# A change to a kernel

A Trainium2 kernel in Tile. Each change is traced through the code before it is run; then its result is given, and at the end why.

## The inputs

From the reference program:

~~~python
D_MODEL = 1024
BATCH = 1
SEQ = 1024
DEPTH = 1
DEC_BATCH = 1
DEC_SEQ = 1024
PAST_LEN = 128
BRANCH_W = D_MODEL // 2
N_BRANCH = 4
CONV_W = 4
NORM_EPS = 1e-6
LRU_W = BRANCH_W
LRU_BLOCKS = 4
LRU_BLOCK_W = LRU_W // LRU_BLOCKS
LRU_C = 8.0
GLA_HEADS = 4
GLA_DK = BRANCH_W // 2 // GLA_HEADS
GLA_DV = BRANCH_W // GLA_HEADS
GLA_RANK = 16
GLA_TAU = 16.0
GLA_CHUNK = 64
DN_HEADS = 4
DN_DK = BRANCH_W // DN_HEADS
DN_DV = BRANCH_W // DN_HEADS
DN_CHUNK = 64
S5_GROUP_W = 16
S5_GROUPS = BRANCH_W // S5_GROUP_W
S5_STATE = 64
IN_WIDTHS = (
    LRU_W, LRU_W,
    GLA_HEADS * GLA_DK, GLA_HEADS * GLA_DK, GLA_HEADS * GLA_DV, BRANCH_W, 2 * GLA_RANK,
    3 * BRANCH_W, BRANCH_W, 4 * DN_HEADS,
    BRANCH_W, BRANCH_W,
)
D_IN = sum(IN_WIDTHS)
kernel_name = 'hybrid_bidir_rglru_gla_gdn_s5'
_first_inputs = setup_inputs
_narrow_inputs = setup_inputs
~~~

The reference program's inputs, by name, type and shape:

~~~text
x_prompt: float32 [1, 1024, 1024]
x_sample: float32 [1, 1024, 1024]
norm_g: float32 [1, 1024]
w_in: float32 [1, 1024, 5680]
lru_conv_w: float32 [1, 4, 512]
lru_conv_b: float32 [1, 512]
lru_w_a: float32 [1, 2, 4, 128, 128]
lru_b_a: float32 [1, 2, 512]
lru_w_x: float32 [1, 2, 4, 128, 128]
lru_b_x: float32 [1, 2, 512]
lru_lambda: float32 [1, 2, 512]
gla_w_up: float32 [1, 2, 16, 256]
gla_b_up: float32 [1, 2, 256]
gla_norm_g: float32 [1, 128]
dn_conv_w: float32 [1, 4, 1536]
dn_a_log: float32 [1, 2, 4]
dn_dt_bias: float32 [1, 2, 4]
dn_norm_g: float32 [1, 128]
s5_lambda_re: float32 [1, 2, 32, 64]
s5_lambda_im: float32 [1, 2, 32, 64]
s5_log_dt: float32 [1, 2, 32]
s5_b_re: float32 [1, 2, 32, 64, 16]
s5_b_im: float32 [1, 2, 32, 64, 16]
s5_c_re: float32 [1, 2, 32, 16, 64]
s5_c_im: float32 [1, 2, 32, 16, 64]
s5_d: float32 [1, 512]
s5_w_glu: float32 [1, 512, 512]
s5_b_glu: float32 [1, 512]
w_branch: float32 [1, 4, 512, 1024]
w_merge_gate: float32 [1, 4, 1024, 1024]
b_merge_gate: float32 [1, 4, 1024]
w_out: float32 [1, 1024, 1024]
final_norm_g: float32 [1024]
~~~

## The kernel

This version passes the check below. Parts that the changes do not touch are left out, as marked.

~~~python
from contextlib import ExitStack
import concourse.bass as bass
import concourse.tile as tile
from concourse import mybir
from concourse._compat import with_exitstack
F32 = mybir.dt.float32
F32R = mybir.dt.float32r
I32 = mybir.dt.int32
AF = mybir.ActivationFunctionType
ALU = mybir.AluOpType
AX = mybir.AxisListType
PSUM = bass.MemoryType.PSUM
DRAM = bass.MemoryType.DRAM
D = 1024
T = 1024
W = 512
NT = T // 128
EPS = 1e-6
BIG = 1e30
LRU_X, LRU_G = 0, 512
GLA_Q, GLA_K, GLA_V, GLA_G, GLA_LR = 1024, 1280, 1536, 2048, 2560
DN_QKV, DN_G, DN_BA = 2592, 4128, 4640
S5_U, S5_G = 4656, 5168
# ... lines 24 to 29 stand in the diff
    def pool(name, bufs=1, space=None, stack=ctx, side=None):
        kw = {} if space is None else {"space": space}
        if side:
# ... lines 33 to 46 stand in the diff
                    self.at = (line[0], i)
# ... lines 48 to 55 stand in the diff
    ps = {}
    def banks(stack, **nb):
        ps["pool"] = pool(nm("psp"), 1, PSUM, stack)
        ps["nb"] = nb
    def bank(tag):
        return ps["pool"].tile([128, 512], F32, tag=tag, bufs=ps["nb"][tag], name=nm(tag))
    def weave(*gens):
        live = [[(x[2:] or (0.0,))[0], (1.0 - (x[2:] or (0.0,))[0]) / x[0], x[1]] for x in gens]
# ... lines 64 to 72 stand in the diff
                          reason="program order")
    def mm(*a, **kw):
        PE.matmul(*a, **kw)
    def transpose(*a):
        PE.transpose(*a)
    def act(out, in_, func, **kw):
        return S.activation(out=out, in_=in_, func=func, **kw)
    def tt(eng, out, a, b, op):
        eng.tensor_tensor(out, a, b, op)
    def ts(eng, out, a, s1, s2, o1, o2=None):
        if o2 is None:
            eng.tensor_scalar(out, a, s1, None, o1)
        else:
            eng.tensor_scalar(out, a, s1, s2, o1, o2)
    def stt(out, a, s, b, o1, o2):
        V.scalar_tensor_tensor(out, a, s, b, o1, o2)
# ... lines 89 to 91 left out
    HALVES = (slice(0, 512), slice(512, 1024))
    def nm(p):
        cnt[0] += 1
        return f"{p}{cnt[0]}"
# ... lines 96 to 144 left out
        for _ in range(3):
# ... lines 146 to 151 left out
        return tc.high_priority(offset=n)
    def split_tile(pl, size, srcs, n, tag="w", rb=2, hb=2, to=None):
        raw = pl.tile([128, size], F32, tag=tag + "raw", bufs=rb, name=nm("raw"))
        if to:
            hi, lo = to
# ... lines 157 to 166 stand in the diff
        per = min(kt, size // m)
        out = []
        for q in range(0, kt, per):
            def srcs(raw, q=q):
                yield (raw[:, :per * m].rearrange("p (k c) -> p k c", k=per),
                       src[(k0 + q) * 128:(k0 + q + per) * 128, c0:c0 + m].rearrange("(k p) c -> p k c", p=128))
            hi, lo = split_tile(pl, size, srcs, per * m, "w", rb, hb)
            for k in range(per):
                out.append((hi[:, k * m:(k + 1) * m], lo[:, k * m:(k + 1) * m]))
# ... lines 176 to 185 stand in the diff
    def mm3(out, ws, xs):
        run(mm3_steps(out, ws, xs))
    def put_y(y, s, n, b):
        dma(ysp[s, n, b * 128:(b + 1) * 128], y)
    w_in = A["w_in"][0]
# ... lines 191 to 197 left out
    qkv_d = dr.tile([8, 4, 128, T], F32, name="qkv_d")
    gat_d = dr.tile([8, 128, T], F32, name="gat_d")
# ... lines 200 to 206 left out
    def make_xn(s, st, bufs=1):
        xp = pool(f"xp{s}", bufs, stack=st)
        ss = xp.tile([128, NT], F32, name=f"ss{s}")
        xn = [xnp.tile([128, 2, T], F32R, tag=f"xn{k}", name=f"xn{s}_{k}") for k in range(8)]
        def gen():
            for g in range(2):
# ... lines 213 to 219 left out
                ms = xp.tile([128, 4], F32, tag="ms", name=nm("ms"))
# ... lines 221 to 224 left out
                for k in range(8):
# ... lines 226 to 229 left out
                    act(xn[k][:, 0, c], p, AF.Copy, scale=norm_g[:, k:k + 1])
                    stt(xn[k][:, 1, c], p, norm_g[:, k:k + 1], xn[k][:, 0, c].bitcast(F32),
                        ALU.mult, ALU.subtract)
                yield
        return xn, gen()
    def proj_steps(xn, wp, src, c0, m, evac, tag="pj"):
        ws = wcols(wp, src, 0, 8, c0, m)
        for hf, sl in enumerate(HALVES):
            p = bank(tag)
# ... lines 239 to 252 stand in the diff
                    mm(p[:, :256], a, b, start=(n == 0), stop=(n == 23))
                    n += 1
            with soon():
                evac(i, p[:, :256])
    def gate_steps(xn, wp, c0, out):
        def evac(hf, sl, p):
# ... lines 259 to 279 stand in the diff
        raw = pl_.tile([128, size], F32, tag="wraw", bufs=rb, name=nm("raw"))
        v = raw.rearrange("p (k c) -> p k c", k=8)
        for c0, n, col0 in ((0, 32, GLA_LR), (32, 16, DN_BA), (48, 16, DN_BA)):
# ... lines 283 to 291 left out
        for sl in HALVES:
            p = bank("pj")
            for k, w in enumerate(ws):
                if k:
                    mm(p[:48], w[:, 0:48], xn[k][:, 1, sl], start=False, stop=False)
                mm(p[:112], w, xn[k][:, 0, sl], start=(k == 0), stop=(k == 7))
                if k == 0:
                    mm(p[:48], w[:, 0:48], xn[k][:, 1, sl], start=False, stop=False)
# ... lines 300 to 306 stand in the diff
        pv = p[:, 0:384].rearrange("p (c x) -> p c x", c=8)
        z = pl.tile([128, 2, 2, 4, 8], F32, name=f"z{s}")
# ... lines 309 to 317 left out
        act(e, e, AF.Exp, scale=-1.0)
        lp = log1p_acc(pl, e, [128, 128], "z")
        lnb = pl.tile([128, 64], F32, name=f"lnb{s}")
        stt(lnb, zf[:, 0:64], 0.0, lp[:, 0:64], ALU.min, ALU.subtract)
# ... lines 322 to 327 stand in the diff
        gd = gf.rearrange("p (d x) -> p d x", d=2)
        ts(V, g[:, :, 0], gd, 196608.0, None, ALU.add)
        ts(V, g[:, :, 0], g[:, :, 0], 196608.0, None, ALU.subtract)
# ... lines 331 to 336 stand in the diff
        mm(pg[:, 64:128], t_lo, f2(g[:, 1]), start=True, stop=True)
        mm(pg[:, 128:256], ones, g.rearrange("p d x y -> p (d x y)"), start=True, stop=True)
        GG = pl.tile([128, 2, 2, 2, 32], F32, name=f"GG{s}")
        V.tensor_copy(GG.rearrange("p a d x y -> p (a d x y)"), pg[:, 0:256])
# ... lines 341 to 403 stand in the diff
            p = bank("cr")
            for c in range(4):
                transpose(p[:, c * 128:(c + 1) * 128], qs[:, g, c * 128:(c + 1) * 128], ident)
            i = act(LN[:, 0, g * 16:(g + 1) * 16].rearrange("p (r c) -> p r c", c=4),
                    p.rearrange("p (c r x) -> p r c x", c=4, x=32)[:, :, :, 0], AF.Ln, bias=eps_t)
        act(LN[:, 1], LN[:, 1], AF.Ln, bias=eps_t)
        last_ln[:] = [i]
    def dn_rows(s, pr, LN, pl):
        wt = lambda shape, tag: pl.tile(shape, F32, tag=tag, name=nm(tag))
# ... lines 413 to 450 left out
        pr.update(scl=scl, sch=sch, ex=ex)
# ... lines 452 to 455 left out
        wt = lambda shape, tag, bufs=None: pl.tile(shape, F32, tag=tag, name=nm(tag), bufs=bufs)
        slab = lambda: pl.tile([128, T], F32, tag="sl", bufs=8, name=nm("sl"))
# ... lines 458 to 519 left out
        of = lambda t_, b: t_[b * 64:b * 64 + 64, 0:256].rearrange("p (q x) -> p q x", q=4)
# ... lines 521 to 588 left out
        wt = lambda shape, tag, bufs=None: pl.tile(shape, F32, tag=tag, name=nm(tag), bufs=bufs)
        slab = lambda: pl.tile([128, T], F32, tag="sl", bufs=9, name=nm("sl"))
# ... lines 591 to 596 left out
        at, qd = [], []
# ... lines 598 to 615 left out
        for g4 in range(2):
# ... lines 617 to 625 left out
        X = []
# ... lines 627 to 684 left out
    def norm_out(pl, tag, ots, ng, sg, dst, sq, on, wait=1, wait2=0):
        wt = lambda shape, tag: pl.tile(shape, F32, tag=tag, name=nm(tag))
# ... lines 687 to 700 left out
        for g4 in range(2):
            p = bank(tag)
            for c in range(4):
                transpose(p[:, c * 128:(c + 1) * 128], on3[:, g4 * 4 + c], ident)
            sl = slice(g4 * 512, (g4 + 1) * 512)
            stt(y[:, sl], p, ng[:, 0:1], sg[:, sl], ALU.mult, ALU.mult)
# ... lines 707 to 788 stand in the diff
            for hf in range(2):
                sl = slice(hf * 512, (hf + 1) * 512)
                p = bank("gl")
# ... lines 792 to 821 left out
            for g4 in range(2):
                p = bank("gl")
                for c in range(4):
# ... lines 825 to 831 stand in the diff
                p = bank("gl")
# ... lines 833 to 841 left out
            for i in range(1, NT - 1):
                c = i if d == 0 else 7 - i
                cn = c + 1 if d == 0 else c - 1
                stt(Smd[:, cn], Smd[:, c], sm[:, 1, c:c + 1], Smd[:, cn], ALU.mult, ALU.add)
# ... lines 846 to 858 stand in the diff
            pz = [bank("gl").rearrange("p (c d n) -> p c d n", c=2, d=2) for h in range(2)]
            for j in range(2):
                cs = slice((c2 + j) * 128, (c2 + j + 1) * 128)
# ... lines 862 to 865 left out
            for h in range(2):
                sc = wt([128, 2, 128], f"sc{h}")
# ... lines 868 to 873 stand in the diff
                cs = slice(c * 128, (c + 1) * 128)
                o = slice(j * 128, (j + 1) * 128)
                use = [d for d in range(2) if (c > 0 if d == 0 else c < 7)]
                for n, d in enumerate(use):
                    for h in range(2):
                        mm(po[h][:, o], qd[d][hp[h], cs], Sm[d][hp[h], c], start=(n == 0), stop=False)
                for h in range(2):
# ... lines 881 to 887 stand in the diff
            for e in ends:
                run(e) if _ else next(e)
# ... lines 890 to 894 left out
    def cmul(ore, oim, are, aim, bre, bim, ta, tb, eng=V):
# ... lines 896 to 902 left out
    def s5_rot(rot, pl):
        for qd in range(NQ):
            gs = slice(qd * 4, qd * 4 + 4)
            E = pl.tile([128, 3, 4, 128], F32, tag="E", name=nm("E"))
            V.memset(E[:, 0, :, 0:1], 1.0)
            V.memset(E[:, 1, :, 0:1], 0.0)
            for lv in range(7):
                m = 1 << lv
                b0, b1 = bc(rot[:, 0, lv, gs], m), bc(rot[:, 1, lv, gs], m)
                e0, e1 = E[:, 0, :, 0:m], E[:, 1, :, 0:m]
                f0, f1 = E[:, 0, :, m:2 * m], E[:, 1, :, m:2 * m]
                tv = pl.tile([128, 4, 64], F32, tag="tm", name=nm("tm"))[:, :, 0:m]
                tv2 = pl.tile([128, 4, 64], F32, tag="tm2", name=nm("tm2"))[:, :, 0:m]
                if lv == 0:
                    for ri in range(2):
                        V.tensor_copy(E[:, ri, :, 1:2], rot[:, ri, 0, gs].unsqueeze(2))
                    continue
                tt(V, f0, e0, b0, ALU.mult)
                tt(V, tv, e1, b1, ALU.mult)
                tt(V, f0, f0, tv, ALU.subtract)
                tt(G, f1, e0, b1, ALU.mult)
                tt(G, tv2, e1, b0, ALU.mult)
                tt(G, f1, f1, tv2, ALU.add)
            G.tensor_copy(E[:, 2], bc(rot[:, 0, 7, gs], 128))
            G.memset(E[0:64, 2, :, 0:1], 0.0)
            G.memset(E[64:128, 2, :, 127:128], 0.0)
            yield
            dma(rot_d[qd], E)
    def s5_setup(pl, rot):
# ... lines 932 to 935 left out
        lre, lim = t32(), t32()
# ... lines 937 to 942 stand in the diff
        ldt = t32()
        for d in range(2):
            dma(ldt[d * 64:(d + 1) * 64], A["s5_log_dt"][0, d].partition_broadcast(64))
# ... lines 946 to 967 left out
        act(cs, r, AF.Sin, scale=0.5)
# ... lines 969 to 978 left out
        are, aim = pw[:, 0, 1], pw[:, 1, 1]
# ... lines 980 to 1000 left out
        for _ in range(3):
# ... lines 1002 to 1006 left out
        with ExitStack() as st:
# ... lines 1008 to 1018 left out
            cc = ep.tile([128, 2, 32, 16], F32, name="s5cc")
            for i, nme in enumerate(("s5_c_re", "s5_c_im")):
                p = bank("st")
                for b in range(4):
# ... lines 1023 to 1028 stand in the diff
            for ri in range(2):
                for t_ in range(8):
                    V.tensor_copy(pwo[0:64, 0, ri, :, t_], pw[0:64, ri, 7 - t_])
# ... lines 1032 to 1038 left out
            for qd in range(NQ):
                gs = slice(qd * 4, qd * 4 + 4)
                prod = {}
                for io, src in ((0, bb), (1, cc)):
# ... lines 1043 to 1057 left out
                    tt(eng, M[:, :, 1], M[:, :, 1], tq4, ALU.add)
                    if io == 1:
                        ts(eng, M[:, :, 1], M[:, :, 1], -1.0, None, ALU.mult)
# ... lines 1061 to 1066 stand in the diff
                    for g in range(4):
                        transpose(p[:, g * 128:(g + 1) * 128],
                                     Mi[:, g, ri].rearrange("p j t -> p (j t)"), ident)
                    S.copy(Ti[:, :, ri], p.rearrange("p (g n) -> p g n", g=4))
                dma(tin_d[qd], Ti)
                for ri in range(2):
                    V.tensor_copy(CA[0:64, ri, :, 8:15], Mo[0:64, :, ri, 0:7])
# ... lines 1074 to 1079 stand in the diff
                        mm(p[g * 32:g * 32 + 16, 0:240], bb[:, ri, qd * 4 + g],
                           CA[:, ri, g].rearrange("p l i -> p (l i)"), start=(ri == 0), stop=(ri == 1))
# ... lines 1082 to 1089 left out
    def s5_core(s, xn, wp, pl):
        wt = lambda shape, tag, bufs=None: pl.tile(shape, F32, tag=tag, name=nm(tag), bufs=bufs)
        def u_block(b):
# ... lines 1093 to 1109 stand in the diff
                for g in range(4):
                    mm(p[:, g * 128:(g + 1) * 128], tin[:, g, ri], uT[:, g], start=True, stop=True)
                pz.append(p.rearrange("p (g n) -> p g n", g=4))
            return uT, E, pz
        def scan(qd, uT, E, pz):
# ... lines 1115 to 1144 left out
        def tail(qd, uT, tk, tout, s0, s1):
# ... lines 1146 to 1153 left out
            act(zt[0][:, qd % 2 * 4:qd % 2 * 4 + 4], p.rearrange("p (g c) -> p g c", g=4), AF.Gelu_apprx_tanh)
            if qd % 2 == 1:
# ... lines 1156 to 1173 stand in the diff
                sg = fp.tile([128, 512], F32, tag=tag, bufs=2, name=nm("fg"))
                act(sg, p, AF.Sigmoid, bias=bmg[:, n, m:m + 1])
                dma(gs_d[s, n, m, :, sl], sg)
            yield from proj_steps(xn, wp, A["w_merge_gate"][0, n], m * 128, 128, ev)
            done.add((s, n, m))
# ... lines 1179 to 1205 left out
    def beside(gen, n, other):
        for i, _ in enumerate(gen):
            if i % n == n - 1:
                next(other, None)
            yield
        run(other)
# ... lines 1212 to 1215 left out
                sg = yp.tile([128, 512], F32, tag="sg", bufs=2, name=nm("sg"))
# ... lines 1217 to 1238 left out
                sg = yp.tile([128, 512], F32, tag="sg", bufs=2, name=nm("sg"))
# ... lines 1240 to 1243 left out
                    sg = yp.tile([128, 512], F32, tag="sg", bufs=2, name=nm("sg"))
# ... lines 1245 to 1266 left out
        for hf, sl in enumerate(HALVES):
# ... lines 1268 to 1318 left out
                        def srcs(raw, k=k, cs=cs):
                            yield raw, A["w_out"][0, k * 128:(k + 1) * 128, cs]
# ... lines 1321 to 1327 left out
                finish(0, 4)
# ... lines 1329 to 1342 stand in the diff
    wp = (pool("wp"), 512, 2, 4)
    ident = cp.tile([128, 128], F32, name="ident")
    G.memset(ident, 0.0)
    G.affine_select(out=ident, in_=ident, pattern=[[-1, 128]], compare_op=ALU.not_equal,
                    fill=1.0, base=0, channel_multiplier=1)
    norm_g = col(A["norm_g"][0], 8, "norm_g")
    with ExitStack() as st:
        banks(st, cr=8)
        xn, g = make_xn(0, st, 2)
        weave((2, g))
    def last_part(s, mg, me):
        xn = None
# ... lines 1355 to 1362 left out
    for s in range(nseq):
        if s:
            xn = last_part(s - 1, mg, me)
        with ExitStack() as br:
            fp = pool(f"fg{s}", 1, stack=br)
            bp = pool(f"bp{s}", 1, stack=br)
            with ExitStack() as st:
# ... lines 1370 to 1372 left out
                if s == 0:
                    with ExitStack() as st2:
                        sp = pool("small", 1, stack=st2)
                        ones = cp.tile([128, 128], F32, name="ones")
# ... lines 1377 to 1399 left out
                        dn_cw = cp.tile([128, 12, 4], F32, name="dn_cw")
# ... lines 1401 to 1406 left out
                        lru_cw = cp.tile([128, 4, 4], F32, name="lru_cw")
# ... lines 1408 to 1423 left out
                        sp8 = cp.tile([128, 8], F32, name="sp8")
# ... lines 1425 to 1433 left out
                        sp8n = cp.tile([128, 8], F32, name="sp8n")
                        ts(V, sp8n, sp8, -1.0, None, ALU.mult)
                        gla_bn = cp.tile([128, 2, 2], F32, name="gla_bn")
                        ts(V, gla_bn, gla_bu, -1.0, None, ALU.mult)
# ... lines 1438 to 1471 stand in the diff
        with ExitStack() as st:
            banks(st, pj=3, cr=1, r0=1, r1=1, ot=2)
            yp = pool(f"my{s}", 1, stack=st)
            with ExitStack() as s2:
                cpl = pool(f"dr{s}", 1, stack=s2)
                cor = chain(*(dn_core2(s, h, xn, pr, cpl) for h in range(4)))
                later = [(2, m) for m in range(7, 0, -1)]
# ... lines 1479 to 1487 left out
                steps = 96 + 96 + 3 * 64 + 16 * sum((s, n, m) not in done for n in (0, 1, 3) for m in range(8))
                each = 110
# ... lines 1490 to 1496 stand in the diff
        'lru_w_x', 'lru_b_x', 'lru_lambda', 'gla_w_up', 'gla_b_up', 'gla_norm_g', 'dn_conv_w',
# ... lines 1498 to 1519 left out
~~~

## The check

Each version is built for the chip and then run in the instruction-level simulator with its race detector on. The run must end, and the outputs must be finite and agree with the reference within bounds. A version can fail by a data race, a semaphore race, a deadlock, NaN or inf, wrong values, a read of memory that it has not written, or a refusal by the build. The simulator fills memory that was never written with NaN and refuses most reads of bytes that still belong to an earlier tile. Tile gives a tile its slot at its first write; tiles of one tag take their slots in the order in which the code first writes them, while other ready work may be reordered; a deadlock over slots is found when the kernel is built.

## Change 1, to the kernel above

~~~diff
--- before.py
+++ after.py
@@ -24,6 +24,96 @@
 G5 = 32
 TC = 8
 NQ = 8
+class Clock:
+    NEUTRAL = ("Copy", "Square", "Abs", "Relu", "Identity")
+    def __init__(self):
+        self.t = dict.fromkeys("PVSGD", 0.0)
+        self.ready, self.used, self.birth, self.slots, self.stored = {}, {}, {}, {}, {}
+        self.acc, self.behind, self.func = 0.0, 0, None
+    def new(self, key, bufs, name):
+        q = self.slots.setdefault(key, [])
+        if len(q) >= bufs:
+            self.birth[name] = self.used.get(q[-bufs], 0.0)
+        q.append(name)
+    @staticmethod
+    def free(ap):
+        n = 1
+        for _, k in ap.ap[1:]:
+            n *= k
+        return n
+    @staticmethod
+    def region(ap):
+        lo = hi = ap.offset
+        for st, k in ap.ap:
+            lo, hi = lo + min(0, st * (k - 1)), hi + max(0, st * (k - 1))
+        return lo, hi
+    def cost(self, eng, what, out, ins, kw):
+        n = max([self.free(x) for x in ins] + [self.free(out)])
+        if eng == "P":
+            n = self.free(ins[-1])
+            if what == "transpose":
+                return 109.0
+            if ins[0].dtype == F32R:
+                return n / 2.4 + 13.6
+            return 2 * max(n / 1.2 + 4, self.free(ins[0]) / 1.2 + 4)
+        if eng == "V":
+            if "scan" in what:
+                return 300 + 2.25 * n
+            return 90 + 1.15 * n
+        if eng == "G":
+            return 320 + 2.1 * n if what == "tensor_tensor" else 150 + n
+        f = kw.get("func")
+        f = getattr(f, "name", str(f)) if f is not None else "Copy"
+        table = 0.0
+        if f not in self.NEUTRAL and f != self.func:
+            self.func, table = f, 1280.0
+        return 200 + 0.84 * n + table
+    def op(self, eng, what, a, kw):
+        aps = [x for x in a if hasattr(x, "tensor")] + [x for k, x in kw.items() if k != "out" and hasattr(x, "tensor")]
+        out = kw["out"] if "out" in kw else aps.pop(0)
+        now, name = self.t["P"], out.tensor.name
+        r = max(self.birth.get(name, 0.0), self.ready.get(name, 0.0))
+        for x in aps:
+            r = max(r, self.ready.get(x.tensor.name, 0.0))
+        dur = self.cost(eng, what, out, aps, kw)
+        if eng == "P":
+            start = max(now, r)
+            self.t["P"] = start + dur
+            done = start + dur + 230
+        else:
+            done = max(r, self.t[eng], now) + dur + 130
+            self.t[eng] = max(self.t[eng], now) + dur
+        self.note(name, aps, done)
+    def note(self, name, aps, done):
+        if self.behind:
+            done = self.t["P"]
+        self.ready[name] = max(self.ready.get(name, 0.0), done)
+        for x in (name, *(x.tensor.name for x in aps)):
+            self.used[x] = max(self.used.get(x, 0.0), done)
+        if not self.behind:
+            self.acc = max(self.acc, done)
+    def move(self, out, src):
+        now = self.t["P"]
+        r = max(now, self.birth.get(out.tensor.name, 0.0))
+        if src.space == DRAM:
+            lo, hi = self.region(src)
+            for l2, h2, t in self.stored.get(src.tensor.name, ()):
+                if l2 <= hi and lo <= h2:
+                    r = max(r, t)
+        else:
+            r = max(r, self.ready.get(src.tensor.name, 0.0))
+        n = 4.0
+        for _, k in out.ap:
+            n *= k
+        done = max(r, self.t["D"]) + 2300 + n / 180
+        self.t["D"] = max(self.t["D"], now) + n / 180
+        if out.space == DRAM:
+            self.stored.setdefault(out.tensor.name, []).append((*self.region(out), done))
+            self.used[src.tensor.name] = max(self.used.get(src.tensor.name, 0.0), done)
+        else:
+            self.note(out.tensor.name, (), done)
+class At(float):
+    pass
 @with_exitstack
 def tile_hybrid_trunk(ctx: ExitStack, tc: tile.TileContext, A):
     nc = tc.nc
@@ -33,14 +123,23 @@
             kw["side"] = side
         if space is not DRAM:
             kw["reuse_waits"] = "tile"
-        return stack.enter_context(tc.tile_pool(name=name, bufs=bufs, **kw))
+        return Pool(stack.enter_context(tc.tile_pool(name=name, bufs=bufs, **kw)), bufs)
+    clk = Clock()
+    class Pool:
+        def __init__(self, p, bufs):
+            self.p, self.bufs = p, bufs
+        def tile(self, *a, **kw):
+            t = self.p.tile(*a, **kw)
+            clk.new((id(self), kw.get("tag") or kw.get("name")), kw.get("bufs") or self.bufs, t.tensor.name)
+            return t
     class Line:
-        def __init__(self, eng, on=True):
-            self.eng, self.on, self.at = eng, on, None
+        def __init__(self, eng, key, on=True):
+            self.eng, self.key, self.on, self.at = eng, key, on, None
         def __getattr__(self, name):
             f = getattr(self.eng, name)
             def call(*a, **kw):
                 i = f(*a, **kw)
+                clk.op(self.key, name, a, kw)
                 if line[0] and self.on:
                     if self.at and self.at[0] == line[0]:
                         after(i, self.at[1])
@@ -48,8 +147,10 @@
                 return i
             return call
     line = [0]
-    V, S, G, PE = Line(nc.vector, False), Line(nc.scalar, False), Line(nc.gpsimd, False), Line(nc.tensor)
-    dma = nc.sync.dma_start
+    V, S, G, PE = Line(nc.vector, "V", False), Line(nc.scalar, "S", False), Line(nc.gpsimd, "G", False), Line(nc.tensor, "P")
+    def dma(out, src):
+        clk.move(out, src)
+        return nc.sync.dma_start(out, src)
     cp = pool("const")
     dr = pool("dram", space=DRAM)
     xnp = pool("xnp")
@@ -64,9 +165,48 @@
         while live:
             e = min(live, key=lambda x: x[0])
             try:
-                e[0] += e[1] * (next(e[2]) or 1.0)
+                x = next(e[2])
+                e[0] += e[1] * (x if isinstance(x, (int, float)) and x and not isinstance(x, At) else 1.0)
             except StopIteration:
                 live.remove(e)
+    class Chain:
+        def __init__(self, gen):
+            self.gen, self.at, self.acc, self.dense, self.live = gen, 0.0, 0.0, False, True
+        def when(self):
+            return self.at() if callable(self.at) else self.at
+        def step(self):
+            clk.acc = 0.0
+            try:
+                x = next(self.gen)
+            except StopIteration:
+                self.live, x = False, "E"
+            self.acc = max(self.acc, clk.acc)
+            self.dense = x == "D"
+            if not self.dense:
+                self.at = x if isinstance(x, At) or callable(x) else self.acc
+                self.acc = 0.0
+    def mesh(chains, fill=None):
+        line[0] = nm("l")
+        chains, fill, holder = [Chain(g) for g in chains], fill and Chain(fill), None
+        while live := [x for x in chains if x.live]:
+            now = clk.t["P"]
+            small = [x for x in live if not x.dense and (w := x.when()) is not None and w <= now]
+            x = small[0] if small else holder
+            if x is None:
+                dense = [x for x in live if x.dense] or ([fill] if fill and fill.live else [])
+                if dense:
+                    x = dense[0]
+                else:
+                    x = min((x for x in live if x.when() is not None), key=lambda x: x.when())
+            x.step()
+            if x.dense:
+                holder = x
+            elif holder is x:
+                holder = None
+        while fill and holder is fill:
+            fill.step()
+            holder = fill if fill.dense else None
+        line[0] = 0
     def after(i, j):
         tc.add_manual_dep(i.ins, j.ins.name,
                           mybir.DependencyInfo(mybir.DependencyClass.NoSync, mybir.DependencyReason.DATA),
@@ -157,10 +297,12 @@
         else:
             hi = pl.tile([128, size], F32R, tag=tag + "hi", bufs=hb, name=nm("hi"))
             lo = pl.tile([128, size], F32R, tag=tag + "lo", bufs=hb, name=nm("lo"))
+        clk.behind += 1
         for view, src in srcs(raw):
             dma(view, src)
         S.copy(hi[:, :n], raw[:, :n])
         tt(G, lo[:, :n], raw[:, :n], hi[:, :n].bitcast(F32), ALU.subtract)
+        clk.behind -= 1
         return hi, lo
     def wcols(wp, src, k0, kt, c0, m):
         pl, size, rb, hb = wp
@@ -176,10 +318,10 @@
         return out
     def mm3_steps(out, ws, xs):
         for k, (wh, wl) in enumerate(ws):
+            yield "D"
             xh, xl = xs(k)
             for n, (a, b) in enumerate(((wh, xh), (wh, xl), (wl, xh))):
                 mm(out, a, b, start=(k == 0 and n == 0), stop=(k == len(ws) - 1 and n == 2))
-            yield
     def run(gen):
         for _ in gen:
             pass
@@ -239,14 +381,14 @@
             yield from mm3_steps(p[:m], ws, lambda k: (xn[k][:, 0, sl], xn[k][:, 1, sl]))
             with soon():
                 evac(hf, sl, p[:m])
-    def proj_cm(*a):
-        run(proj_steps(*a))
     def proj_tok(xn, wp, src, c0, toks, evac):
         ws = wcols(wp, src, 0, 8, c0, 256)
         for i, tsl in enumerate(toks):
             p = bank("pj")
             n = 0
             for k in range(8):
+                if k % 2 == 0:
+                    yield "D"
                 wh, wl = ws[k]
                 xh, xl = xn[k][:, 0, tsl], xn[k][:, 1, tsl]
                 for a, b in ((xh, wh), (xh, wl), (xl, wh)):
@@ -259,21 +401,20 @@
             act(out[:, sl], p, AF.Sigmoid)
             tt(V, out[:, sl], out[:, sl], p, ALU.mult)
         yield from proj_steps(xn, wp, w_in, c0, 128, evac)
-    def gate_block(*a):
-        run(gate_steps(*a))
     def conv_in(xn, wp, up, c0):
         V.memset(up[:, 0:2], 0.0)
         V.memset(up[:, T + 2:T + 3], 0.0)
         def evac(hf, sl, p):
             S.copy(up[:, 2 + hf * 512:2 + (hf + 1) * 512], p)
-        proj_cm(xn, wp, w_in, c0, 128, evac)
+        yield from proj_steps(xn, wp, w_in, c0, 128, evac)
     def conv(out, up, cw, bias=None):
+        n = out.shape[1]
         if bias is None:
-            ts(V, out, up[:, 0:T], cw[:, 0:1], None, ALU.mult)
+            ts(V, out, up[:, 0:n], cw[:, 0:1], None, ALU.mult)
         else:
-            ts(V, out, up[:, 0:T], cw[:, 0:1], bias, ALU.mult, ALU.add)
+            ts(V, out, up[:, 0:n], cw[:, 0:1], bias, ALU.mult, ALU.add)
         for j in range(1, 4):
-            stt(out, up[:, j:j + T], cw[:, j:j + 1], out, ALU.mult, ALU.add)
+            stt(out, up[:, j:j + n], cw[:, j:j + 1], out, ALU.mult, ALU.add)
     def misc(s, xn, wp, pl):
         t = pl.tile([48, T], F32, name=f"misc{s}")
         pl_, size, rb, hb = wp
@@ -300,7 +441,7 @@
             S.copy(t[:, sl], p[64:112])
             tt(V, t[:, sl], t[:, sl], p[:48], ALU.add)
         return t
-    def dn_prep(s, ms, pl):
+    def dn_prep(s, ms, pr, pl):
         p = bank("cr")
         for c in range(NT):
             transpose(p[:, c * 48:(c + 1) * 48], ms[:, c * 128:(c + 1) * 128], ident[0:48, 0:48])
@@ -322,6 +463,7 @@
         g = pl.tile([128, 2, 2, 32], F32, name=f"g{s}")
         gf = pl.tile([128, 64], F32, name=f"gf{s}")
         stt(gf, zf[:, 64:128], 0.0, lp[:, 64:128], ALU.max, ALU.add)
+        yield
         gv = gf.rearrange("p (x c) -> p x c", c=8)
         tt(V, gv, gv, bc(dn_ea, 8), ALU.mult)
         ts(V, gf, gf, -1.0, -256.0, ALU.mult, ALU.max)
@@ -331,6 +473,7 @@
         tt(V, g[:, :, 1], gd, g[:, :, 0], ALU.subtract)
         beta = cp.tile([128, 64], F32, tag="beta", name=f"beta{s}")
         act(beta, lnb, AF.Exp)
+        yield
         pg = bank("cr")
         f2 = lambda a: a.rearrange("p x y -> p (x y)")
         mm(pg[:, 0:64], t_up, f2(g[:, 0]), start=True, stop=True)
@@ -341,63 +484,66 @@
         dec = cp.tile([128, 2, 32], F32, tag="dec", name=f"dec{s}")
         tt(V, dec, GG[:, 1, :, 0], GG[:, 1, :, 1], ALU.add)
         act(dec, dec, AF.Exp)
-        return dict(G=GG, lnb=lnb.rearrange("p (d x) -> p d x", d=2), beta=beta, dec=dec.rearrange("p d x -> p (d x)"))
-    def dn_proj(s, xn, wp, pl, LN, rows, pr, ms, tp):
+        pr.update(G=GG, lnb=lnb.rearrange("p (d x) -> p d x", d=2), beta=beta, dec=dec.rearrange("p d x -> p (d x)"))
+    def dn_proj(s, xn, wp, pl, LN, pr, tp):
         wt = lambda shape, tag, bufs=2: pl.tile(shape, F32, tag=tag, name=nm(tag), bufs=bufs)
-        def first(h, i):
-            up = wt([128, T + 4], "dup")
-            conv_in(xn, wp, up, DN_QKV + i * 512 + h * 128)
-            cv = wt([128, T], "dcv")
-            conv(cv, up, dn_cw[:, i * 4 + h])
-            sg = wt([128, T], "dsg")
-            act(sg, cv, AF.Sigmoid)
-            tt(G, cv, cv, sg, ALU.mult)
-            return cv, sg
-        def second(h, i, cv, sg):
-            u = s * 4 + h
-            if i < 2:
-                dma(qkv_d[u, i], cv)
-            if i == 0:
-                act(sg, cv, AF.Square)
-                p = bank("sm")
-                rows = [slice(32 * (h % 2 * 2 + hf), 32 * (h % 2 * 2 + hf) + 1) for hf in range(2)]
-                for r, sl in zip(rows, HALVES):
-                    mm(p[r], ones[:, 0:1], sg[:, sl], start=True, stop=True)
-                for r in rows:
-                    S.copy(qs[r, h // 2], p[r])
-            if i >= 1:
-                dst = wt([128, 8, 128], "dtk")
-                for g4 in range(2):
-                    p = bank("cr")
-                    for c in range(4):
-                        cc = g4 * 4 + c
-                        transpose(p[:, c * 128:(c + 1) * 128], cv[:, cc * 128:(cc + 1) * 128], ident)
-                    S.copy(dst[:, g4 * 4:g4 * 4 + 4], p.rearrange("p (c n) -> p c n", c=4))
-                dma(qkv_d[u, 1 + i].rearrange("p (c n) -> p c n", c=8), dst)
-                if i == 1:
-                    act(sg, dst.rearrange("p c n -> p (c n)"), AF.Square)
-                    V.tensor_reduce(LN[:, 1, h * 8:h * 8 + 8], sg.rearrange("p (c n) -> p c n", c=8), AX.X, ALU.add)
+        made = []
+        def first():
+            for h in range(4):
+                for i in range(3):
+                    if len(made) > 1:
+                        yield lambda: 0.0 if len(made) < 2 else None
+                    up = wt([128, T + 4], "dup")
+                    yield from conv_in(xn, wp, up, DN_QKV + i * 512 + h * 128)
+                    cv = wt([128, T], "dcv")
+                    conv(cv, up, dn_cw[:, i * 4 + h])
+                    sg = wt([128, T], "dsg")
+                    act(sg, cv, AF.Sigmoid)
+                    clk.acc = 0.0
+                    tt(G, cv, cv, sg, ALU.mult)
+                    made.append((h, i, cv, sg, clk.acc))
+                gt = wt([128, T], "dgt", 1)
+                yield from gate_steps(xn, wp, DN_G + h * 128, gt)
+                dma(gat_d[s * 4 + h], gt)
+        def second():
+            for _ in range(12):
+                yield lambda: made[0][4] if made else None
+                h, i, cv, sg, _ = made[0]
+                u = s * 4 + h
+                if i < 2:
+                    dma(qkv_d[u, i], cv)
+                if i == 0:
+                    act(sg, cv, AF.Square)
+                    yield
+                    p = bank("sm")
+                    rows = [slice(32 * (h % 2 * 2 + hf), 32 * (h % 2 * 2 + hf) + 1) for hf in range(2)]
+                    for r, sl in zip(rows, HALVES):
+                        mm(p[r], ones[:, 0:1], sg[:, sl], start=True, stop=True)
+                    for r in rows:
+                        S.copy(qs[r, h // 2], p[r])
+                if i >= 1:
+                    dst = wt([128, 8, 128], "dtk")
+                    for g4 in range(2):
+                        p = bank("cr")
+                        for c in range(4):
+                            cc = g4 * 4 + c
+                            transpose(p[:, c * 128:(c + 1) * 128], cv[:, cc * 128:(cc + 1) * 128], ident)
+                        S.copy(dst[:, g4 * 4:g4 * 4 + 4], p.rearrange("p (c n) -> p c n", c=4))
+                    dma(qkv_d[u, 1 + i].rearrange("p (c n) -> p c n", c=8), dst)
+                    if i == 1:
+                        act(sg, dst.rearrange("p c n -> p (c n)"), AF.Square)
+                        V.tensor_reduce(LN[:, 1, h * 8:h * 8 + 8], sg.rearrange("p (c n) -> p c n", c=8), AX.X, ALU.add)
+                made.pop(0)
+                if (h, i) == (3, 1):
+                    yield
+                    dn_norms(qs, LN)
+                    rows_ = dn_rows(s, pr, LN, tp)
+                    next(rows_)
+                    yield
+                    run(rows_)
         qs = pl.tile([128, 2, 512], F32, name=nm("qs"))
         G.memset(qs, 0.0)
-        pend = None
-        for h in range(4):
-            for i in range(4):
-                if (h, i) == (0, 1):
-                    pr.update(dn_prep(s, ms, tp))
-                if i < 3:
-                    new = (h, i) + first(h, i)
-                else:
-                    new = None
-                    if h == 3:
-                        dn_norms(qs, LN)
-                        next(rows)
-                    gt = wt([128, T], "dtk")
-                    gate_block(xn, wp, DN_G + h * 128, gt)
-                    dma(gat_d[s * 4 + h], gt)
-                if pend:
-                    second(*pend)
-                pend = new
-                yield
+        return second(), first()
     last_ln = []
     def dn_norms(qs, LN):
         for g in range(2):
@@ -707,82 +853,79 @@
             if wait2 and g4 == 0:
                 yield wait2
         put_y(y, *dst)
-    def lru_block(s, b, xn, wp, pl):
-        two = ("r", "i", "sg")
+    def lru_all(s, xn, wp, pl):
+        two = ("r", "i")
         wt = lambda shape, tag, dt=F32: pl.tile(shape, dt, tag=tag, name=nm(tag), bufs=2 if tag in two else 1)
-        up = wt([128, T + 4], "up")
-        conv_in(xn, wp, up, LRU_X + b * 128)
-        yield
-        xc = wt([128, T], "xc")
-        conv(xc, up, lru_cw[:, b], lru_cb[:, b:b + 1])
-        xh, xl = wt([128, T], "xh", F32R), wt([128, T], "xl", F32R)
-        S.copy(xh, xc)
-        tt(G, xl, xc, xh.bitcast(F32), ALU.subtract)
-        def srcs(raw):
-            v = raw[:, :512].rearrange("p (a d c) -> p a d c", a=2, d=2)
-            yield v[:, 0], A["lru_w_a"][0, :, b].rearrange("d i j -> i d j")
-            yield v[:, 1], A["lru_w_x"][0, :, b].rearrange("d i j -> i d j")
-        hi, lo = split_tile(pl, 512, srcs, 512, "lw", 1, 1)
-        sg = wt([128, T], "sg")
-        gate = gate_steps(xn, wp, LRU_G + b * 128, sg)
-        def half():
-            for _ in range(8):
-                next(gate, None)
-        half()
-        yield 0.4
-        hv = []
-        for d in range(2):
-            gts = []
-            for gi, bias in ((0, lru_ba), (1, lru_bx)):
-                r = wt([128, T], ("r", "i")[gi])
-                mi = slice((gi * 2 + d) * 128, (gi * 2 + d + 1) * 128)
-                for hf in range(2):
-                    sl = slice(hf * 512, (hf + 1) * 512)
-                    p = bank("lr")
-                    for n, (a, x) in enumerate(((hi, xh), (hi, xl), (lo, xh))):
-                        mm(p, a[:, mi], x[:, sl], start=(n == 0), stop=(n == 2))
-                    act(r[:, sl], p, AF.Sigmoid, bias=bias[:, d, b:b + 1])
-                gts.append(r)
-                if gi == 0:
-                    if d == 0:
-                        half()
-                        run(gate)
-                    yield 0.4
-            r, ig = gts
-            j = d * 4 + b
-            tt(G, ig, ig, xc, ALU.mult)
-            a = wt([128, T], "a")
-            act(a, r, AF.Exp, scale=sp8n[:, j:j + 1])
-            act(r, r, AF.Tanh, scale=sp8[:, j:j + 1])
-            a2 = wt([128, T + 4], "up")[:, 0:T]
-            act(a2, a, AF.Square)
-            stt(r, a2, 1.0, r, ALU.add, ALU.mult)
-            act(r, r, AF.Sqrt)
-            tt(V, ig, ig, r, ALU.mult)
-            if d == 0:
-                V.tensor_tensor_scan(ig, a, ig, 0.0, ALU.mult, ALU.add)
-            else:
-                V.tensor_tensor_scan(ig[:, ::-1], a[:, ::-1], ig[:, ::-1], 0.0, ALU.mult, ALU.add)
-            hv.append(ig)
+        def front(b):
+            up = wt([128, T + 4], "up")
+            yield from conv_in(xn, wp, up, LRU_X + b * 128)
+            xc = wt([128, T], "xc")
+            xh, xl = wt([128, T], "xh", F32R), wt([128, T], "xl", F32R)
+            cb = lru_cb[:, b:b + 1]
+            for sl in HALVES:
+                conv(xc[:, sl], up[:, sl.start:sl.stop + 3], lru_cw[:, b], cb)
+                S.copy(xh[:, sl], xc[:, sl])
+                tt(G, xl[:, sl], xc[:, sl], xh[:, sl].bitcast(F32), ALU.subtract)
+            def srcs(raw):
+                v = raw[:, :512].rearrange("p (a d c) -> p a d c", a=2, d=2)
+                yield v[:, 0], A["lru_w_a"][0, :, b].rearrange("d i j -> i d j")
+                yield v[:, 1], A["lru_w_x"][0, :, b].rearrange("d i j -> i d j")
+            hi, lo = split_tile(pl, 512, srcs, 512, "lw", 1, 1)
+            return xc, xh, xl, hi, lo
+        def products(b, xc, xh, xl, hi, lo):
+            r, ig = ([wt([128, T], t_) for _ in range(2)] for t_ in two)
+            for d in range(2):
+                for gi, (dst, bias) in enumerate(((r[d], lru_ba), (ig[d], lru_bx))):
+                    mi = slice((gi * 2 + d) * 128, (gi * 2 + d + 1) * 128)
+                    for sl in HALVES:
+                        p = bank("lr")
+                        for n, (a, x) in enumerate(((hi, xh), (hi, xl), (lo, xh))):
+                            mm(p, a[:, mi], x[:, sl], start=(n == 0), stop=(n == 2))
+                        act(dst[:, sl], p, AF.Sigmoid, bias=bias[:, d, b:b + 1])
+                    yield At(0.0)
+                tt(G, ig[d], ig[d], xc, ALU.mult)
+            return r, ig
+        def scans(b, r, ig):
+            sg = wt([128, T], "sg")
+            gate = gate_steps(xn, wp, LRU_G + b * 128, sg)
+            for d in range(2):
+                j = d * 4 + b
+                a = wt([128, T], "a")
+                act(a, r[d], AF.Exp, scale=sp8n[:, j:j + 1])
+                act(r[d], r[d], AF.Tanh, scale=sp8[:, j:j + 1])
+                a2 = wt([128, T], "a2")
+                act(a2, a, AF.Square)
+                stt(r[d], a2, 1.0, r[d], ALU.add, ALU.mult)
+                act(r[d], r[d], AF.Sqrt)
+                tt(V, ig[d], ig[d], r[d], ALU.mult)
+                h = ig[d]
+                if d == 0:
+                    V.tensor_tensor_scan(h, a, h, 0.0, ALU.mult, ALU.add)
+                else:
+                    V.tensor_tensor_scan(h[:, ::-1], a[:, ::-1], h[:, ::-1], 0.0, ALU.mult, ALU.add)
+            yield from gate
+            tt(G, ig[0], ig[0], ig[1], ALU.add)
+            tt(V, sg, ig[0], sg, ALU.mult)
+            put_y(sg, s, 0, b)
+        new = yield from front(0)
+        for b in range(4):
             yield
-        tt(G, hv[0], hv[0], hv[1], ALU.add)
-        tt(V, sg, hv[0], sg, ALU.mult)
-        put_y(sg, s, 0, b)
-        yield 0.01
+            got = yield from products(b, *new)
+            if b < 3:
+                new = yield from front(b + 1)
+            yield from scans(b, *got)
     def gla_pair(s, pr, xn, ms, wp, pl):
         wt = lambda shape, tag, dt=F32: pl.tile(shape, dt, tag=tag, name=nm(tag))
         q, k = wt([128, T], "q"), wt([128, T], "k")
         for t_, c0 in ((q, GLA_Q), (k, GLA_K)):
             def ev(hf, sl, p, t_=t_):
                 S.copy(t_[:, sl], p)
-            proj_cm(xn, wp, w_in, c0 + pr * 128, 128, ev)
-            yield
+            yield from proj_steps(xn, wp, w_in, c0 + pr * 128, 128, ev)
         vt = wt([128, 8, 256], "vt")
         def evv(i, p):
             V.tensor_copy(vt[:, i], p)
-        proj_tok(xn, wp, w_in, GLA_V + pr * 256,
-                 [slice(c * 128, (c + 1) * 128) for c in range(NT)], evv)
-        yield
+        yield from proj_tok(xn, wp, w_in, GLA_V + pr * 256,
+                            [slice(c * 128, (c + 1) * 128) for c in range(NT)], evv)
         qd, ki, Sm = [], [], []
         for d in range(2):
             Ab, Rl = wt([128, T], "Ab"), wt([128, T], "Rl")
@@ -825,7 +968,7 @@
                     cc = g4 * 4 + c
                     transpose(p[:, c * 128:(c + 1) * 128], k_[:, cc * 128:(cc + 1) * 128], ident)
                 S.copy(kT[:, g4 * 4:g4 * 4 + 4], p.rearrange("p (c n) -> p c n", c=4))
-            yield 0.3
+            yield
             Smd = wt([128, 8, 128], f"Sm{d}")
             own = (slice(0, 4), slice(4, 7)) if d == 0 else (slice(4, 8), slice(1, 4))
             for cg in own:
@@ -846,13 +989,14 @@
             use_c = slice(1, 8) if d == 0 else slice(0, 7)
             tt(V, Smd[:, use_c], Smd[:, use_c], bc(sm[:, 0, use_c], 128), ALU.mult)
             Sm.append(Smd)
-            yield
+            if d == 0:
+                yield At(0.0)
         sgs = []
         for h in range(2):
             sg = wt([128, T], "qk"[h])
-            gate_block(xn, wp, GLA_G + (pr * 2 + h) * 128, sg)
+            yield from gate_steps(xn, wp, GLA_G + (pr * 2 + h) * 128, sg)
             sgs.append(sg)
-            yield
+        yield
         ot = [wt([128, 8, 128], "kT"), wt([128, 8, 128], "Rl")]
         hp = [slice(0, 64), slice(64, 128)]
         for c2 in range(0, NT, 2):
@@ -868,6 +1012,7 @@
                 tt(V, sc, pz[h][:, :, 1], dmul.unsqueeze(1).to_broadcast([128, 2, 128]), ALU.mult)
                 V.copy_predicated(sc, m_su.unsqueeze(1).to_broadcast([128, 2, 128]), pz[h][:, :, 0])
                 scs.append(sc)
+            yield
             po = [bank("gl") for h in range(2)]
             for j in range(2):
                 c = c2 + j
@@ -881,7 +1026,8 @@
                     mm(po[h][:, o], scs[h][:, j], vt[:, c, h * 128:(h + 1) * 128], start=False, stop=True)
             for h in range(2):
                 S.copy(ot[h][:, c2:c2 + 2], po[h][:, 0:256].rearrange("p (c n) -> p c n", c=2))
-            yield
+            yield At(0.0)
+        yield
         ends = [norm_out(pl, "gl", [ot[h]], gla_ng, sgs[h], (s, 1, pr * 2 + h), wt([128, T], ("Ab", "qd0")[h]),
                          ot[h].rearrange("p c n -> p (c n)")) for h in range(2)]
         for _ in range(2):
@@ -937,6 +1083,7 @@
         for src, dst in ((A["s5_lambda_re"], lre), (A["s5_lambda_im"], lim)):
             ld = pl.tile([32, 2, 64], F32, tag="lld", name=nm("lld"))
             dma(ld, src[0].rearrange("d g p -> g d p"))
+            yield
             p = bank("st")
             transpose(p[:, 0:32], ld.rearrange("g d p -> g (d p)"), ident[0:32, 0:32])
             V.tensor_copy(dst, p[:, 0:32])
@@ -1023,6 +1170,7 @@
                     ld = ep.tile([128, 2, 64], F32, tag="cld", name=nm("cld"))
                     for d in range(2):
                         dma(ld[:, d], A[nme][0, d, b * 8:(b + 1) * 8].rearrange("g i p -> (g i) p"))
+                    yield
                     transpose(p[:, b * 128:(b + 1) * 128], ld.rearrange("x d p -> x (d p)"), ident)
                 V.tensor_copy(cc[:, i].rearrange("p g i -> p (g i)"), p)
             pwo = ep.tile([128, 2, 2, 32, 8], F32, name="s5pwo")
@@ -1061,6 +1209,7 @@
                     prod[io] = M
                 Mi, Mo = prod[0], prod[1]
                 dma(tout_d[qd], Mo.rearrange("p g r t i -> p g r (t i)"))
+                yield
                 Ti = ep.tile([128, 4, 2, 128], F32, tag="Ti", name=nm("Ti"))
                 for ri in range(2):
                     p = bank("st")
@@ -1074,6 +1223,7 @@
                     V.tensor_copy(CA[64:128, ri, :, 0:7], Mo[64:128, :, ri, 1:8])
                     ts(V, CA[:, ri, :, 7], cc[:, ri, gs], 1.0 if ri == 0 else -1.0, None, ALU.mult)
                 Kt = ep.tile([16, 4, 240], F32, tag="Kt", name=nm("Kt"))
+                yield
                 p = bank("st")
                 for ri in range(2):
                     for g in range(4):
@@ -1093,17 +1243,18 @@
             ub = wt([128, 8, 128], "ub")
             def ev(hf, sl, p):
                 S.copy(ub[:, :, hf * 64:(hf + 1) * 64], p.rearrange("p (c t) -> p t c", t=8))
-            for i, _ in enumerate(proj_steps(xn, wp, w_in, S5_U + b * 128, 128, ev)):
-                if i % 4 == 3:
-                    yield 0.2
+            yield from proj_steps(xn, wp, w_in, S5_U + b * 128, 128, ev)
             dma(u_d[s, b].rearrange("g (j t) c -> (g j) t c", t=8), ub)
-        def head(qd):
+        def load(qd):
             tin = wt([128, 4, 2, 128], "tin")
             uT = wt([128, 4, 128], "uT", 2)
             E = wt([128, 3, 4, 128], "E", 2)
+            clk.acc = 0.0
             dma(uT, u_d[s, qd // 2, qd % 2 * 4:qd % 2 * 4 + 4].rearrange("g x c -> x g c"))
             dma(tin, tin_d[qd])
             dma(E, rot_d[qd])
+            return At(clk.acc), tin, uT, E
+        def head(tin, uT, E):
             pz = []
             for ri in range(2):
                 p = bank("s5")
@@ -1156,18 +1307,21 @@
                 for t_ in range(8):
                     dma(z_d[s, qd // 2].rearrange("(g i) t c -> t i g c", g=8)[t_], zt[0][t_ * 16:(t_ + 1) * 16])
         yield from u_block(0)
-        pend = None
+        pend, t = None, 0.0
         for qd in range(NQ):
+            at, *got = load(qd)
             if qd % 2 == 0 and qd < NQ - 2:
                 yield from u_block(qd // 2 + 1)
-            new = head(qd)
-            yield 0.1
+            yield at
+            new = head(*got)
             if pend:
+                yield At(t)
                 tail(*pend)
+            clk.acc = 0.0
             pend = (qd, *scan(qd, *new))
-            yield 0.9
+            t = clk.acc
+        yield At(t)
         tail(*pend)
-        yield 0.1
     def pre_gates(s, blocks, xn, wp, fp, tag="fg"):
         for n, m in blocks:
             def ev(hf, sl, p):
@@ -1329,14 +1483,10 @@
     nseq = 2
     done = set()
     pre = [[(n, m) for m in (1, 5, 3, 7, 2, 6, 4) for n in (0, 1, 3)] + [(0, 0)] for _ in range(2)]
-    def blocks(gen, n):
-        for i, _ in enumerate(gen):
-            if i % n == n - 1:
-                yield
-    def early(s, n, start, xn, wp, fp):
-        r, pre[s] = pre[s][:n], pre[s][n:]
-        return [(n, blocks(pre_gates(s, r, xn, wp, fp), 16), start)] if n else []
-    NP = ((2, 0, 11, 4, 2, 3, 3), (0, 0, 10, 4, 2, 4, 2))
+    def gates(s, xn, wp, fp):
+        while pre[s]:
+            yield from pre_gates(s, [pre[s].pop(0)], xn, wp, fp)
+            yield "E"
     def chain(*gens):
         for g in gens:
             yield from g
@@ -1438,34 +1588,26 @@
                 pr = {}
                 LN = tp.tile([128, 2, 32], F32, name=nm("LN"))
                 dp = pool(f"dp{s}", 1, stack=st)
-                rows = dn_rows(s, pr, LN, tp)
-                todo = [(16, dn_proj(s, xn, wp, dp, LN, rows, pr, ms, tp))]
-                todo += early(s, NP[s][0], 0.2, xn, wp, fp)
+                todo = [dn_prep(s, ms, pr, tp), *dn_proj(s, xn, wp, dp, LN, pr, tp)]
                 if s == 0:
                     rot = bp.tile([128, 2, 8, 32], F32, name="rot")
-                    todo.append((8, s5_setup(pool("s5s", 1, stack=st), rot)))
-                weave(*todo)
-                weave(*early(s, NP[s][1], 0, xn, wp, fp))
-                run(rows)
+                    todo.append(s5_setup(pool("s5s", 1, stack=st), rot))
+                mesh(todo, gates(s, xn, wp, fp))
             with ExitStack() as st:
                 banks(st, pj=3, lr=2, dn=3)
                 pl = pool(f"lru{s}", 1, stack=st)
                 cpl = pool(f"dc{s}", 1, stack=st)
-                lru = chain(*(lru_block(s, b, xn, wp, pl) for b in range(4)))
                 cor = chain(*(dn_core1(s, p, pr, cpl) for p in range(2)))
-                todo = [(30, cor), (16, lru), *early(s, NP[s][2], 0.15, xn, wp, fp)]
+                todo = [cor, lru_all(s, xn, wp, pl)]
                 if s == 0:
-                    todo.append((8, s5_rot(rot, pool("s5e", 1, stack=st)), 0.1))
-                weave(*todo)
-                weave(*early(s, NP[s][3], 0, xn, wp, fp))
+                    todo.append(s5_rot(rot, pool("s5e", 1, stack=st)))
+                mesh(todo, gates(s, xn, wp, fp))
             with ExitStack() as st:
                 banks(st, pj=3, gl=3, s5=2)
                 spl = pool(f"s5p{s}", 1, stack=st)
                 pl = pool(f"gla{s}", 1, stack=st)
                 gla = chain(*(gla_pair(s, p, xn, ms, wp, pl) for p in range(2)))
-                weave((54, gla), (12, s5_core(s, xn, wp, spl)),
-                      *early(s, NP[s][4], 0.3, xn, wp, fp),
-                      *early(s, NP[s][5], 0.85, xn, wp, fp))
+                mesh([s5_core(s, xn, wp, spl), gla], gates(s, xn, wp, fp))
         me = ExitStack()
         mp = pool(f"mg{s}", 1, stack=me, side="right")
         mg = [mp.tile([128, T], F32, name=f"mg{s}_{m}") for m in range(8)]
@@ -1490,7 +1632,7 @@
                 weave((4 * each, cor), (steps, mer))
                 line[0] = 0
             ys, ld = branch(2)
-            run(beside(pre_gates(s, later[:NP[s][6]], xn, wp, yp, "sg"), 2, ld))
+            run(beside(pre_gates(s, later[:3 - s], xn, wp, yp, "sg"), 2, ld))
             run(merge(s, 2, xn, mg, wp, yp, ys))
     last_part(nseq - 1, mg, me)
 _INS = ['x_prompt', 'x_sample', 'norm_g', 'w_in', 'lru_conv_w', 'lru_conv_b', 'lru_w_a', 'lru_b_a',
~~~

### Trace

1. Hunks in order.
- `Clock`, `At`: a Python time model; no instruction.
- `Pool`, `Line`, `dma`: wrappers that feed the model; `PE` remains a `Line` with `on=True`.
- `Chain`, `mesh`: a new interleaver that sets `line[0]`.
- `split_tile`: `clk.behind` counting. `mm3_steps`: `yield "D"` before each k group. `proj_tok`: now a generator.
- `conv_in`, `conv`: generator and width from `out`. `dn_prep`: three pieces, fills `pr`.
- `dn_proj`: split into `first` and `second`, sharing `made`; tags `dup`, `dcv`, `dsg`, `dtk`, new `dgt`.
- `lru_all`: replaces `lru_block`; `r`, `i` at two buffers, `sg` at one, new `a2`.
- `gla_pair`, `s5_setup`, `s5_core`: yields moved; projections inlined with `yield from`.
- Driver: three `mesh` calls replace the `weave` calls; `gates` is the fill.

2. Operands of the added instructions. In `front` of `lru_all`, `conv` now runs on halves: `up[:, sl.start:sl.stop + 3]` with n = 512 reads columns j to j+511 of the slice. For the second half the last is column 1026 of a 1028 wide tile. `conv_in` writes 0:2, 2:1026 and 1026:1027, so all the columns read are written. In `scans`, `a2` is a plain [128, 1024] tile, written by `Square` before `stt` reads it. These are SBUF operands on S, V and G, as before.

3. `made` in `dn_proj`: can all callables return None, so that `min` in `mesh` sees nothing? With `made` empty, `second` gives None, but `first` waits only behind `len(made) > 1`. With two entries `first` gives None, while `second` gives `made[0][4]`, a number. They cannot both be blocked. For `dcv` with two slots: `first` writes a third `cv` only after `made.pop(0)`, which follows every read of the oldest. Trip (0,0) fills one, (0,1) two, then (0,2) waits; at (3,2) the same. This closes on the guard line.

4. `pr` before `dn_rows`: `next(rows_)` is emitted at (h, i) = (3, 1), after eleven projections. `dn_prep` stands first in `todo`, so it is picked first whenever its time is due; it has only two yields. Its end by then rests on the model's times, which look ample. The body of `dn_rows` is left out.

5. Who owns `holder` in `mesh`? `small = [x for x in live if not x.dense and ...]`, `x = small[0] if small else holder`, then `if x.dense: holder = x`. A chain that was holder and is in the middle of a dense run loses its place when another chain is picked as small and comes back with "D". The displaced chain is dense, hence never in `small`; it resumes only after the new holder yields something other than "D". The question is what the displaced chain keeps.

6. What it keeps: `proj_steps` runs `ws = wcols(wp, src, 0, 8, c0, m)`, then `bank(tag)`, then `mm3_steps`, whose first act is `yield "D"`. At that yield the weight tiles have been written and no matmul issued. With `wp = (pool("wp"), 512, 2, 4)`, `size` = 512 and `hb` = 4. For m = 128, `per = min(8, 512 // 128)` = 4, so q = 0, 4: two `whi` and two `wlo` tiles. For m = 256 in `proj_tok`, `per` = 2, so q = 0, 2, 4, 6: four of each. Both tags have four slots, shared by all chains.

7. First and second mesh against that count. In the first only `first` and the fill use `wp`: 2 + 2 = 4 slots. Further projections of `first` recycle its own two, whose matmuls are already earlier on PE. In the second, `lru_all` and the fill again make 2 + 2. The split weights `lw` have their own tag in `pl`. Those counts fit. `pj` has three banks in the second mesh, with at most one held open by the displaced chain; the first mesh's bank counts are left out.

8. Third mesh: `mesh([s5_core(s, xn, wp, spl), gla], gates(s, xn, wp, fp))`. By hand from the start:
- Both chains have `at` = 0.0 and `dense` False, so both are small. `small[0]` is `s5_core`: `yield from u_block(0)`, `wcols` with m = 128, two `whi` written, then "D". `holder` = s5.
- Next trip: `gla` is still small since 0.0 <= now. Its step makes `q`, `k`, `wcols` for GLA_Q, two `whi`, then "D". `holder` = gla. Four slots are in use; s5 has issued no matmul.
- s5 is dense, so `small` is empty and `gla` runs on. The q projection is 2 halves of 8 groups, all "D". The k projection follows without any other yield; its two tiles take q's slots.
- Then `yield from proj_tok(...)`: its `wcols` writes four `whi` tiles. Two can take k's slots once k's matmuls end. The third needs a slot held by s5's `u_block(0)`.

9. Can s5's matmuls come earlier and release those slots? In the trace they follow all of `proj_tok`, since between the q projection and its end `gla_pair` yields only "D". Could Tile then move them ahead, as other ready work? `mesh` sets `line[0] = nm("l")`, and `Line.call` does `after(i, self.at[1])` for every `PE` instruction with `on` True. `after` adds a manual dependency "program order". So s5's first matmul depends on the last `proj_tok` matmul.

10. Can `proj_tok` issue enough with only two tiles? For token group i = 0, `for k in range(8)` takes `ws[k]`; k = 4 lies in the third tile. Its first two tiles are read again by i = 1 to 7, so they cannot be given up. Hence: matmul i = 0, k = 4 waits for `S.copy(hi...)` into the third tile; that waits for a slot; the only candidates are s5's two tiles, released by s5's matmuls; those wait for `proj_tok`'s matmuls. The cycle closes. The choice of slot does not matter: 2 + 4 = 6 live tiles stand against 4 slots.

11. Remaining places. In `s5_setup`, `p = bank("st")` is taken before a new yield but first written after it, and the printed code shows no other chain on `st`. The `uT` and `E` loads before `u_block` have two buffers each. Neither shows a fault. The left-out parts of `dn_core1` were not followed.

12. Weighing: one fault is found, and it does not rest on the time model, since both chains start at 0.0. It arises for s = 0, at the first steps of the third mesh, and is a slot cycle, which is found when the kernel is built, before any run could show a race or a value. The forecast is a deadlock over the `whi`/`wlo` slots.

Verdict before the run: it deadlocks (chance of passing: 6 in 100).

### Result

The version deadlocked.

~~~text
DeadlockException: Deadlock detected!
Tile tin1006_6353 (needed by I-6357, InstDMACopy from kernel.py::153) is waiting for a slot of tag 'tin' of pool 's5p0' (bufs=1); all of that tag's slots are held by tin969_6165.
Tile tout1034_6468 (needed by I-6470, InstDMACopy from kernel.py::153) is waiting for a slot of tag 'tout' of pool 's5p0' (bufs=1); all of that tag's slots are held by tout996_6319.
Tile tk1035_6469 (needed by I-6471, InstDMACopy from kernel.py::153) is waiting for a slot of tag 'tk' of pool 's5p0' (bufs=1); all of that tag's slots are held by tk997_6320.
Tile E1046_6504 (needed by I-6507, InstDMACopy from kernel.py::153) is waiting for a slot of tag 'E' of pool 's5p0' (bufs=2); all of that tag's slots are held by E1008_6355, E971_6167.
Tile hi948_5861 (needed by I-5864, InstTensorCopy from kernel.py::141) is waiting for a slot of tag 'whi' of pool 'wp' (bufs=4); all of that tag's slots are held by hi916_5705, hi919_5711, hi942_5849, hi945_5855.
Tile raw973_6172 (needed by I-6175, InstDMACopy from kernel.py::153) is waiting for a slot of tag 'wraw' of pool 'wp' (bufs=2); all of that tag's slots are held by raw947_5860, raw950_5866.
If the tiles on a line above must be live at the same time, raise bufs= for their tag or give some of them another tag.
  line 1658, in kernel: with _tile.TileContext(nc, schedule_with_timeline_sim=True) as tc:
~~~

## Trying a fix

Steps 5 to 10 hold. In the `whi` line, hi916 and hi919 are the displaced `u_block(0)` pair, hi942 and hi945 the first two `proj_tok` tiles, and hi948 its third. The `tin`, `tout`, `tk`, `E` and `wraw` lines follow from it. Weights must be claimed before they are written.

~~~diff
--- before.py
+++ after.py
@@ -201,5 +201,5 @@
             x.step()
             if x.dense:
-                holder = x
+                holder = holder or x
             elif holder is x:
                 holder = None
@@ -376,4 +376,5 @@
         return xn, gen()
     def proj_steps(xn, wp, src, c0, m, evac, tag="pj"):
+        yield "D"
         ws = wcols(wp, src, 0, 8, c0, m)
         for hf, sl in enumerate(HALVES):
~~~

A chain now reports "D" before `wcols`, and a standing holder keeps its place, so only one dense run has weights without their matmuls. `proj_tok` is entered by the holder, and its four tiles fit four slots. Both edits are needed: holder priority alone would leave a waiting pair written. The extra yield shifts `weave` and `beside` slightly, where left-out code may count steps, and a race or slot fault hidden by the deadlock may show. Passing is more likely than not. Chance of passing: 66 in 100.

The patched version passed the check.

The run confirms that the slot deadlock is gone and that no fault behind it stops the check; it was not run on a chip. The patch cures the fault for the check. It gives up writing a waiting chain's weights, in the order of the code, before the standing holder's dense run ends. `proj_tok` has no yield before its own `wcols` and relies on being entered by the holder. Neither hunk was run alone. That `tout` and `tk` follow rests partly on left-out lines.

## Why change 1 failed

A slot held by a suspended chain must not be needed by work that the forced order puts ahead of its release. The rule comes from the slot counts in the code and from `after`, which `mesh` switches on through `line[0]`. Before the change `s5_core` could also pause with two weight tiles held, but the printed `weave` of that phase left `line[0]` at 0. No program-order dependency then kept the paused chain's matmuls behind those of `proj_tok`.

On a chip. The build stops while the instructions are being ordered, so no program exists and nothing reaches a chip.

The trace in hindsight. The forecast was right, by the right cause. Steps 5 to 10 decided it; step 9, the `after` dependency, closes the cycle. Step 4 counts only the convolution projections, while three gate projections of `first` also precede that point; it rested on the model's times and the left-out body of `dn_rows`; step 7 left the first mesh's banks open; step 11 did not follow `dn_core1`. The stopped build did not settle all of these. The patched version passed with those lines unedited, though with the chains in another order, so no fault showed there.

To carry over. When generators sharing a slot tag are interleaved under a forced engine order, check at each yield which slots the suspended one holds with uses still to come, and add them to the largest set another must hold at once before it resumes; the sum must fit the tag's slots.
